# A change to a kernel

A Trainium2 kernel in Tile for eight cores. Each change is traced through the code before it is run; then its result is given, and at the end why.

## The inputs

From the reference program:

~~~python
D_MODEL = 2048
BATCH = 1
SEQ = 512
DEPTH = 1
CHUNK = 64
EPS = 1e-6
MIN_FORGET = 1e-30
A_VAL = 128
A_KEY = 128
A_VW = D_MODEL // 2
A_HEADS = A_VW // A_VAL
A_KW = A_HEADS * A_KEY
B_WIDTH = D_MODEL // 2
B_WINDOWS = (2, 4, 8, 16)
B_GROUPS = len(B_WINDOWS)
B_GW = B_WIDTH // B_GROUPS
IN_SIZES = (A_KW, A_KW, A_VW, A_VW, B_WIDTH, B_WIDTH, D_MODEL, D_MODEL)
IN_COLS = sum(IN_SIZES)
IN_SPLITS = [int(v) for v in np.cumsum(IN_SIZES)[:-1]]
kernel_name = "hybrid_hgrn2_pool_gated_trunk"
_drawn_inputs = setup_float32
def setup_float32(seed: int = 0) -> dict:
    key = jax.random.key(0)
    ks = jax.random.split(key, 16)
    nrm = jax.random.normal
    f32 = jnp.float32
    return {
        "x": nrm(ks[0], (BATCH, SEQ, D_MODEL), f32),
        "c": nrm(ks[1], (BATCH, D_MODEL), f32),
        "w_ada": nrm(ks[2], (DEPTH, D_MODEL, 3 * D_MODEL), f32) * (0.5 * D_MODEL ** -0.5),
        "b_ada": nrm(ks[3], (DEPTH, 3 * D_MODEL), f32) * 0.02,
        "norm_pre": 1.0 + 0.1 * nrm(ks[4], (DEPTH, D_MODEL), f32),
        "norm_post": 1.0 + 0.1 * nrm(ks[5], (DEPTH, D_MODEL), f32),
        "w_in": nrm(ks[6], (DEPTH, D_MODEL, IN_COLS), f32) * D_MODEL ** -0.5,
        "lower_bounds": nrm(ks[7], (DEPTH, A_KW), f32),
        "hgrn_norm": 1.0 + 0.1 * nrm(ks[8], (DEPTH, A_VW), f32),
        "pool_w": nrm(ks[9], (DEPTH, B_GROUPS, B_GW, B_GW), f32) * B_GW ** -0.5,
        "pool_scale": 1.0 + 0.1 * nrm(ks[10], (DEPTH, B_WIDTH), f32),
        "w_proj_a": nrm(ks[11], (DEPTH, A_VW, D_MODEL), f32) * A_VW ** -0.5,
        "w_proj_b": nrm(ks[12], (DEPTH, B_WIDTH, D_MODEL), f32) * B_WIDTH ** -0.5,
        "w_out": nrm(ks[13], (DEPTH, D_MODEL, D_MODEL), f32) * D_MODEL ** -0.5,
    }
def setup_float32(seed=0):
    import zlib
    import numpy as np
    out = dict(_drawn_inputs(seed))
    spreads = {}
    factors = {}
    for name, (base, spread) in spreads.items():
        noise = np.random.default_rng([zlib.crc32(name.encode()), seed]).standard_normal(out[name].shape)
        drawn = base * np.exp(spread * noise) if base else spread * noise
        out[name] = __import__('jax').numpy.asarray(drawn.astype(out[name].dtype))
    for name, factor in factors.items():
        out[name] = (out[name] * factor).astype(out[name].dtype)
    return out
def setup_inputs():
    return {k: jnp.asarray(v).astype(jnp.bfloat16) for k, v in setup_float32(0).items()}
~~~

## The kernel

This version passes the check below.

~~~python
import contextlib
import ml_dtypes
import numpy as np
import concourse.tile as tile
from concourse import bass, mybir
from concourse.masks import make_identity
from concourse.libnrt import PhysicalAddress, logical_to_physical_core_id
from concourse.replica_groups import get_dma_mask_from_physical
BF = mybir.dt.bfloat16
F32 = mybir.dt.float32
U16 = mybir.dt.uint16
A = mybir.AluOpType
AF = mybir.ActivationFunctionType
EPS = 1e-6
MIN_FORGET = 1e-30
GROUPS = [list(range(8))]
WINDOWS = (2, 4, 8, 16)
def input_shard_spec():
    eight = ("core_a", "core_b", "hbm")
    return {
        "x": (None, None, eight),
        "norm_pre": (None, eight),
        "norm_post": (None, eight),
        "hgrn_norm": (None, eight),
        "pool_scale": (None, eight),
    }
def _constants():
    eye = np.eye(128, dtype=np.float32)
    s = np.arange(128)[:, None]
    t = np.arange(128)[None, :]
    def pairs(h):
        return ((s // (2 * h)) == (t // (2 * h))) & (s % (2 * h) < h) & (t % (2 * h) >= h)
    top = (s == t) | pairs(16) | pairs(32) | pairs(64)
    masks = [top, pairs(8), pairs(4), pairs(2), pairs(1)]
    cst = np.concatenate([eye] + [np.tile(m.astype(np.float32), (1, 4)) for m in masks], axis=1)
    bands = []
    for w in WINDOWS:
        d = t - s
        same = ((d >= 0) & (d < w)) / float(w) - eye
        first = ((d >= 0) & (d < w)) / np.minimum(t + 1, w).astype(np.float32) - eye
        prev = (d + 128 < w) / float(w)
        bands.append(np.concatenate([same, prev, first], axis=1))
    return cst.astype(ml_dtypes.bfloat16), np.stack(bands).astype(ml_dtypes.bfloat16)
def kernel(tc: tile.TileContext, ins: dict, outs: list) -> None:
    nc = tc.nc
    V, S, G, T = nc.vector, nc.scalar, nc.gpsimd, nc.tensor
    pid = nc.partition_id()
    out = outs[0][0]
    cst_np, band_np = _constants()
    cst_d = nc.inline_tensor(cst_np, name="cst")
    band_d = nc.inline_tensor(band_np, name="band")
    with (
        tc.sbuf_pool(name="sb", bufs=1) as sb,
        tc.sbuf_pool(name="wk", bufs=2) as wk,
        tc.psum_pool(name="acc", bufs=4) as acc,
        tc.psum_pool(name="aux", bufs=4) as aux,
        tc.manual_schedule(engines={mybir.EngineType.PE, mybir.EngineType.Activation, mybir.EngineType.DVE, mybir.EngineType.Pool, mybir.EngineType.SP}),
    ):
        def st(shape, dt, name, tag=None):
            return sb.tile(shape, dt, name=name, tag=tag or name)
        w_ada = ins["w_ada"][0].rearrange("(k p) n -> p k n", p=128)
        w_in = ins["w_in"][0].rearrange("(k p) n -> p k n", p=128)
        xv = ins["x"][0].rearrange("(a p) n -> p a n", p=128)
        b_ada = ins["b_ada"][0]
        ld = nc.sync.dma_start
        ld_small = nc.gpsimd.dma_start
        rows = st([28, 128], BF, "rows")
        x_own = st([128, 4, 256], BF, "x_own")
        cst = st([128, 128 + 5 * 512], BF, "cst")
        ld(out=x_own[:], in_=xv[:, :, :])
        S.dma_start(out=rows[0:16, :], in_=ins["c"][0].rearrange("(k p) -> k p", p=128))
        ld_small(out=rows[16:18, :], in_=ins["norm_pre"][0].rearrange("(k p) -> k p", p=128))
        ident = cst[:, 0:128]
        make_identity(nc, ident)
        wmt = st([128, 512], BF, "wmt")
        V.memset(wmt[:], 0.0)
        warm = st([128, 2], F32, "warm")
        V.memset(warm[:], 0.0)
        S.activation(warm[:, 1:2], warm[:, 0:1], AF.Sigmoid)
        y_x = [st([128, 8, 256], BF, f"y_x{i}") for i in range(4)]
        V.memset(y_x[0][:, bass.ds(pid, 1), :], 0.0)
        K4 = [slice(4 * j, 4 * j + 4) for j in range(4)]
        K8 = [slice(0, 8), slice(8, 16)]
        wsc = st([128, 16, 256], BF, "wsc", "big_d0")
        for arm in tc.SwitchCoreId([mybir.EngineType.SP], n=128):
            lo = 2048 + arm.logical % 8 * 256
            for ks in K4[:3] + [slice(12, 15), slice(15, 16)]:
                ld(out=wsc[:, ks, :], in_=w_ada[:, ks, lo:lo + 256])
                if ks is K4[0]:
                    ld(out=rows[18:20, :], in_=b_ada[lo:lo + 256].rearrange("(k p) -> k p", p=128))
        hTu = st([128, 4, 16, 128], BF, "hTu", "big_a")
        hmine = st([128, 4, 2, 128], BF, "hmine")
        wsh = st([128, 16, 256], BF, "wsh", "big_d1")
        wg0 = st([128, 16, 256], BF, "wg0")
        wg1 = st([128, 16, 256], BF, "wg1")
        wfq = st([128, 2, 16, 128], BF, "wfq", "big_b")
        wv = st([128, 2, 16, 128], BF, "wv", "big_f")
        wz = st([128, 2, 16, 128], BF, "wz", "big_c")
        ssall = st([128, 8, 4], F32, "ssall")
        shall = st([128, 8, 2], F32, "shall")
        front = contextlib.ExitStack()
        cc = front.enter_context(tc.collective(replica_groups=GROUPS, shared_outs=[ssall[:], shall[:], hTu[:]], sems=6))
        def after(ins, *a, **kw):
            d = ld(*a, **kw)
            tc.add_manual_dep(d.ins, ins.ins.name, mybir.DependencyInfo(mybir.DependencyClass.Sync, mybir.DependencyReason.DATA), reason="load order")
        def gate_cols_src(seg, ks):
            return w_in[:, ks, bass.ds(pid * 256 + seg, 256)]
        def ada_src(seg, ks):
            return w_ada[:, ks, bass.ds(pid * 256 + seg, 256)]
        def mask(m):
            return cst[:, 128 + 512 * m:128 + 512 * (m + 1)]
        mhalf = st([128, 4], F32, "mhalf")
        V.memset(mhalf[:], -0.5)
        ones1 = st([128, 1], BF, "ones1")
        V.memset(ones1[:], 1.0)
        onesb = st([128, 128], BF, "onesb")
        V.memset(onesb[:], 1.0)
        epst = st([128, 1], F32, "epst")
        V.memset(epst[:], EPS)
        Ssuf = st([128, 512], F32, "Ssuf")
        V.memset(Ssuf[:], 1.0)
        def warm_up(n):
            pw_ = acc.tile([128, 512], F32, name="p", tag="acc")
            for _ in range(n):
                T.matmul(pw_[:], wmt[:, 0:128], wmt[:], start=True, stop=True)
        warm_up(5)
        ssx = st([128, 4], F32, "ssx")
        sqj = st([128, 256], F32, "sqj")
        sqk = st([128, 256], F32, "sqk")
        for a in range(4):
            if a % 2:
                ss_ins = S.activation(sqj[:], x_own[:, a, :], AF.Square, accum_out=ssx[:, a:a + 1])
            else:
                V.tensor_tensor_reduce(out=sqk[:], in0=x_own[:, a, :], in1=x_own[:, a, :], scale=1.0, scalar=0.0,
                                                op0=A.mult, op1=A.add, accum_out=ssx[:, a:a + 1])
        for arm in tc.SwitchCoreId([mybir.EngineType.SP], n=128):
            lo = arm.logical % 8 * 256
            for ks in K4[:2] + [slice(8, 11)]:
                after(ss_ins, out=wg0[:, ks, :], in_=w_in[:, ks, 6144 + lo:6400 + lo])
                if ks is K4[1]:
                    ld(out=rows[24:26, :], in_=ins["norm_post"][0].rearrange("(k p) -> k p", p=128))
                    ld(out=rows[26:27, :], in_=ins["hgrn_norm"][:, :])
                    ld(out=rows[27:28, :], in_=ins["pool_scale"][:, :])
            for r0, b0 in ((20, lo), (22, lo + 4096)):
                ld(out=rows[r0:r0 + 2, :], in_=b_ada[b0:b0 + 256].rearrange("(k p) -> k p", p=128))
        prow = aux.tile([128, 1024], BF, name="prow", tag="aux")
        T.transpose(prow[:, 0:16], rows[0:16, :], ident[0:16, 0:16])
        cols = st([128, 28], F32, "cols")
        V.tensor_copy(cols[:, 0:16], prow[:, 0:16])
        csig = st([128, 16], F32, "csig")
        S.activation(csig[:], cols[:, 0:16], AF.Sigmoid)
        cact = st([128, 16], BF, "cact")
        V.tensor_tensor(out=cact[:], in0=cols[:, 0:16], in1=csig[:], op=A.mult)
        S.activation(warm[:, 1:2], epst[:], AF.Abs_reciprocal_sqrt)
        warm_up(4)
        def mod_mms(pm_, w, ks):
            for k in ks:
                for j in range(2):
                    T.matmul(pm_[j][:, 0:1], w[:, k, j * 128:(j + 1) * 128], cact[:, k:k + 1], start=(k == 0), stop=(k == 15))
        sg = [None] * 4
        if True:
            def fsend(n_, dst, src):
                inc = cc.remote_dma_broadcast_einops(dst, src, remote_sem=cc.sems[n_], repeat="R p f -> S p R f")
                cc.wait_inc(cc.sems[n_], inc, acquire=[dst])
            fsend(0, ssall[:], ssx[:])
            rx = st([128, 12], F32, "rx")
            dgx = st([128, 4, 128], BF, "dgx")
            prow = aux.tile([128, 1024], BF, name="prow", tag="aux")
            T.transpose(prow[:, 0:20], rows[0:20, :], ident[0:20, 0:20])
            V.tensor_reduce(out=rx[:, 0:4], in_=ssall[:].rearrange("p r a -> p a r"), axis=mybir.AxisListType.X, op=A.add)
            V.tensor_copy(cols[:, 16:20], prow[:, 16:20])
            S.activation(rx[:, 8:12], rx[:, 0:4], AF.Abs_reciprocal_sqrt, bias=epst[:], scale=1.0 / 2048)
            V.tensor_scalar(cols[:, 18:20], cols[:, 18:20], 1.0, None, op0=A.add)
            V.tensor_tensor(out=cols[:, 19:20], in0=cols[:, 19:20], in1=cols[:, 17:18], op=A.mult)
            def row_scale(a):
                if a == 3:
                    S.activation(dgx[:, a, :], ident, AF.Identity, scale=rx[:, 8 + a:9 + a])
                else:
                    V.tensor_scalar(dgx[:, a, :], ident, rx[:, 8 + a:9 + a], None, op0=A.mult)
            row_scale(0)
            pmod = [aux.tile([128, 512], F32, name="pm_", tag="aux") for _ in range(2)]
            mod_mms(pmod, wsc, range(16))
            pts = [acc.tile([128, 4, 128], F32, name="pt", tag="acc") for _ in range(2)]
            smod = [st([128, 1], F32, f"smod{j}") for j in range(2)]
            def row_tile(a):
                for j in range(2):
                    T.matmul(pts[j][:, a, :], x_own[:, a, j * 128:(j + 1) * 128], dgx[:, a, :], start=True, stop=True)
            def evac(a):
                S.activation(hmine[:, a, 1, :], pts[1][:, a, :], AF.Identity, scale=smod[1][:])
                r = V.tensor_scalar(hmine[:, a, 0, :], pts[0][:, a, :], smod[0][:], None, op0=A.mult)
                fsend(1 + a, hTu[:, a].rearrange("p (r j) f -> p r (j f)", j=2), hmine[:, a].rearrange("p j f -> p (j f)"))
                return r
            row_tile(0)
            pw_ = aux.tile([128, 512], F32, name="pw_", tag="aux")
            def keep_warm(n):
                for _ in range(n):
                    T.matmul(pw_[:], wmt[:, 0:128], wmt[:], start=True, stop=True)
            keep_warm(4)
            V.tensor_scalar(smod[0][:], pmod[0][:, 0:1], cols[:, 18:19], cols[:, 16:17], op0=A.add, op1=A.mult)
            S.activation(smod[1][:], pmod[1][:, 0:1], AF.Identity, scale=cols[:, 17:18], bias=cols[:, 19:20])
            first_ins = evac(0)
            for a in range(1, 4):
                row_scale(a)
            for a in range(1, 4):
                row_tile(a)
            for a in range(1, 4):
                V.memset(y_x[a][:], 0.0)
                evac_ins = evac(a)
            after(first_ins, out=wg0[:, 11:16, :], in_=gate_cols_src(6144, slice(11, 16)))
            after(evac_ins, out=wg1[:, K4[0], :], in_=gate_cols_src(8192, K4[0]))
            for kh in K8:
                after(evac_ins, out=wsh[:, kh, :], in_=ada_src(0, kh))
            after(evac_ins, out=wg1[:, K4[1], :], in_=gate_cols_src(8192, K4[1]))
            for j in range(2):
                after(evac_ins, out=wfq[:, 0, K4[j], :], in_=w_in[:, K4[j], bass.ds(pid * 128 + 1024, 128)])
            V.memset(y_x[0][:], 0.0)
            S.activation(warm[:, 1:2], warm[:, 0:1], AF.Sigmoid)
            keep_warm(5)
            prow = aux.tile([128, 1024], BF, name="prow", tag="aux")
            T.transpose(prow[:, 0:28], rows[:], ident[0:28, 0:28])
            V.tensor_copy(cols[:, 20:28], prow[:, 20:28])
            pg = [acc.tile([128, 512], F32, name="p", tag="acc") for _ in range(4)]
            for a, ks in ((0, range(11)), (0, range(11, 16)), (1, range(16)), (2, range(16)), (3, range(16))):
                for j in range(2):
                    for k in ks:
                        T.matmul(pg[j][:, a * 128:(a + 1) * 128], wg0[:, k, j * 128:(j + 1) * 128], hTu[:, a, k, :], start=(k == 0), stop=(k == 15))
            def gate_early(j, ks):
                for k in ks:
                    T.matmul(pg[j][:].rearrange("p (a f) -> p a f", a=4), wg1[:, k, (j - 2) * 128:(j - 1) * 128], hTu[:, :, k, :],
                             start=(k == 0), stop=False)
            EARLY = (16, 16, 7, 4)
            gate_early(2, range(4))
            pmod = [aux.tile([128, 512], F32, name="pm_", tag="aux") for _ in range(2)]
            mod_mms(pmod, wsh, range(16))
            mshift = st([128, 2], F32, "mshift")
            for j in range(2):
                shift_ins = V.tensor_tensor(out=mshift[:, j:j + 1], in0=pmod[j][:, 0:1], in1=cols[:, 20 + j:21 + j], op=A.add)
            fsend(5, shall[:], mshift[:])
            gate_early(3, range(EARLY[3]))
            gate_early(2, range(4, EARLY[2]))
            hT = st([128, 16, 512], BF, "hT", "big_e")
            shb = st([128, 16], BF, "shb")
            for k in range(16):
                if k == 3:
                    V.tensor_copy(shb[:], shall[:].rearrange("p r j -> p (r j)"))
                ho, hi, sh = hT[:, k, :].rearrange("p (a f) -> p a f", a=4), hTu[:, :, k, :], shall[:, k // 2, k % 2:k % 2 + 1]
                if k % 3 == 1:
                    S.activation(ho, hi, AF.Identity, bias=sh)
                else:
                    V.tensor_scalar(ho, hi, sh, None, op0=A.add)
        front.close()
        def late(*a, **kw):
            after(shift_ins, *a, **kw)
        for j in range(2, 4):
            late(out=wfq[:, 0, K4[j], :], in_=w_in[:, K4[j], bass.ds(pid * 128 + 1024, 128)])
        for kh in K8:
            late(out=wfq[:, 1, kh, :], in_=w_in[:, kh, bass.ds(pid * 128, 128)])
        late(out=wv[:, 1, :, :], in_=w_in[:, :, bass.ds(pid * 128 + 4096, 128)])
        late(out=wv[:, 0, :, :], in_=w_in[:, :, bass.ds(pid * 128 + 2048, 128)])
        grp = pid // 2
        band = st([128, 384], BF, "band")
        late(out=band[:], in_=band_d[bass.ds(grp, 1), :, :].rearrange("a p n -> p (a n)"))
        for kh in K8:
            late(out=wz[:, 0, kh, :], in_=w_in[:, kh, bass.ds(pid * 128 + 5120, 128)])
        late(out=cst[:, 128:], in_=cst_d[:, 128:])
        pw = st([128, 2, 128], BF, "pw")
        pool_w = ins["pool_w"][0].rearrange("g c d -> (g c) d")
        for a in range(2):
            late(out=pw[:, a, :], in_=pool_w[bass.ds(grp * 256 + a * 128, 128), bass.ds((pid % 2) * 128, 128)])
        for kh in K8:
            late(out=wz[:, 1, kh, :], in_=w_in[:, kh, bass.ds(pid * 128 + 3072, 128)])
        late(out=wg1[:, K8[1], :], in_=gate_cols_src(8192, K8[1]))
        wpa = st([128, 8, 256], BF, "wpa")
        wpb = st([128, 8, 256], BF, "wpb")
        wo = st([128, 16, 256], BF, "wo", "big_f")
        wgate = st([128, 16, 256], BF, "wgate", "big_b")
        ya = st([128, 512], BF, "ya")
        yb = st([128, 512], BF, "yb")
        y_all = st([128, 2, 8, 512], BF, "y_all", "big_a")
        ya_all = y_all[:, 0]
        yb_all = y_all[:, 1]
        pool_all = st([128, 8, 512], BF, "pool_all")
        def proj_cols(w, off=0):
            p = acc.tile([128, 512], F32, name="p", tag="acc")
            for k in range(16):
                T.matmul(p[:], w[:, k, off:off + 128], hT[:, k, :], start=(k == 0), stop=(k == 15))
            return p
        with tc.collective(replica_groups=GROUPS, shared_outs=[pool_all[:], y_all[:]], sems=3) as ycc:
            def send(n_, dst, src):
                inc = ycc.remote_dma_broadcast_einops(dst, src, remote_sem=ycc.sems[n_], repeat="R p f -> S p R f")
                ycc.wait_inc(ycc.sems[n_], inc, acquire=[dst])
            pf = aux.tile([128, 512], F32, name="pf", tag="aux")
            def f_part(ks):
                for k in ks:
                    T.matmul(pf[:], wfq[:, 0, k, :], hT[:, k, :], start=(k == 0), stop=(k == 15))
            f_part(range(8))
            pgb = aux.tile([128, 512], F32, name="pgb", tag="aux")
            for j in range(4):
                w_ = wg0 if j < 2 else wg1
                for k in range(EARLY[j]):
                    T.matmul(pgb[:, j:j + 1], w_[:, k, (j % 2) * 128:(j % 2 + 1) * 128], shb[:, k:k + 1],
                             start=(k == 0 and j == 0), stop=(k == EARLY[j] - 1), skip_group_check=True)
            gbias = st([128, 4], F32, "gbias")
            V.tensor_copy(gbias[:], pgb[:, 0:4])
            for j in range(2):
                sg[j] = st([128, 512], BF, f"sgate{j}")
                S.activation(sg[j][:], pg[j][:], AF.Sigmoid, bias=gbias[:, j:j + 1])
            f_part(range(8, 16))
            sf = st([128, 512], F32, "sf")
            kk_ = st([128, 512], F32, "kk_")
            S.activation(sf[:], pf[:], AF.Sigmoid)
            S.activation(kk_[:], pf[:], AF.Sigmoid, scale=-1.0)
            F = st([128, 512], F32, "F")
            P = st([128, 512], F32, "P")
            V.tensor_scalar(F[:], sf[:], MIN_FORGET, None, op0=A.max)
            V.tensor_scalar(P[:], sf[:], MIN_FORGET, None, op0=A.max)
            tots = [F]
            for lv in range(7):
                tv = tots[-1][:].rearrange("p (b two) -> p b two", two=2)
                ntot = st([128, 256 >> lv], F32, f"tot{lv}")
                V.tensor_tensor(out=ntot[:], in0=tv[:, :, 0], in1=tv[:, :, 1], op=A.mult)
                tots.append(ntot)
            pq = proj_cols(wfq[:, 1])
            sq = wk.tile([128, 512], F32, name="sq", tag="sg")
            S.activation(sq[:], pq[:], AF.Sigmoid)
            q = st([128, 512], F32, "q")
            V.tensor_tensor(out=q[:], in0=pq[:], in1=sq[:], op=A.mult)
            vt = st([128, 2, 4, 128], BF, "vt")
            for w_ in (1, 0):
                p = acc.tile([128, 512], F32, name="p", tag="acc")
                for i in range(4):
                    for k in range(16):
                        T.matmul(p[:, i * 128:(i + 1) * 128], hT[:, k, i * 128:(i + 1) * 128], wv[:, w_, k, :], start=(k == 0), stop=(k == 15))
                S.copy(vt[:, w_], p[:].rearrange("p (i f) -> p i f", i=4))
            QK = []
            for lv in range(7):
                h = 1 << lv
                nb = 512 // (2 * h)
                def v4(t):
                    return t[:].rearrange("p (b two h) -> p b two h", two=2, h=h)
                qk = st([128, 512], BF, f"qk{lv}")
                QK.append(qk)
                tv = tots[lv][:].rearrange("p (b two) -> p b two", two=2)
                G.tensor_tensor(out=v4(qk)[:, :, 0, :], in0=v4(kk_)[:, :, 0, :], in1=v4(Ssuf)[:, :, 0, :], op=A.mult)
                V.tensor_tensor(out=v4(qk)[:, :, 1, :], in0=v4(q)[:, :, 1, :], in1=v4(P)[:, :, 1, :], op=A.mult)
                G.tensor_tensor(out=v4(Ssuf)[:, :, 0, :], in0=v4(Ssuf)[:, :, 0, :],
                                in1=tv[:, :, 1:2].broadcast_to([128, nb, h]), op=A.mult)
                V.tensor_tensor(out=v4(P)[:, :, 1, :], in0=v4(P)[:, :, 1, :],
                                in1=tv[:, :, 0:1].broadcast_to([128, nb, h]), op=A.mult)
            tot = tots[7]
            qP = st([128, 512], BF, "qP")
            kS = st([128, 512], BF, "kS")
            qb = st([128, 512], BF, "qb")
            kb = st([128, 512], BF, "kb")
            V.tensor_copy(qb[:], q[:])
            S.copy(kb[:], kk_[:])
            V.tensor_tensor(out=qP[:], in0=q[:], in1=P[:], op=A.mult)
            G.tensor_tensor(out=kS[:], in0=kk_[:], in1=Ssuf[:], op=A.mult)
            pooled = st([128, 512], BF, "pooled")
            pp = aux.tile([128, 512], F32, name="pp", tag="aux")
            for i in range(4):
                o_ = pp[:, i * 128:(i + 1) * 128]
                T.matmul(o_, vt[:, 1, i, :], band[:, 256:384] if i == 0 else band[:, 0:128], start=True, stop=True)
                if i:
                    T.matmul(o_[:, 0:16], vt[:, 1, i - 1, :], band[:, 128:144], start=False, stop=True, skip_group_check=True)
            pooled_ins = V.tensor_copy(pooled[:], pp[:])
            send(0, pool_all[:], pooled[:])
            after(pooled_ins, out=wpb[:], in_=ins["w_proj_b"][0].rearrange("(k p) n -> p k n", p=128)[:, :, bass.ds(pid * 256, 256)])
            after(pooled_ins, out=wpa[:], in_=ins["w_proj_a"][0].rearrange("(k p) n -> p k n", p=128)[:, :, bass.ds(pid * 256, 256)])
            for kh in K8:
                after(pooled_ins, out=wo[:, kh, :], in_=ins["w_out"][0].rearrange("(k p) n -> p k n", p=128)[:, kh, bass.ds(pid * 256, 256)])
            pzb = acc.tile([128, 512], F32, name="p", tag="acc")
            def zb_part(ks):
                for k in ks:
                    T.matmul(pzb[:], wz[:, 0, k, :], hT[:, k, :], start=(k == 0), stop=(k == 15))
            zb_part(range(4))
            pk = aux.tile([128, 1024], BF, name="pk", tag="aux")
            for c in range(3):
                T.transpose(pk[:, c * 128:(c + 1) * 128], kS[:, c * 128:(c + 1) * 128], ident)
            kST = st([128, 384], BF, "kST")
            S.copy(kST[:], pk[:, 0:384])
            sc = st([128, 512], BF, "sc")
            ps = aux.tile([128, 512], F32, name="ps", tag="aux")
            for c in range(4):
                b = c * 128
                T.matmul(ps[:, b:b + 128], kb[:, b:b + 128], qb[:, b:b + 128], start=True, stop=True)
            for lv in (4, 5, 6):
                h = 1 << lv
                for b in range(0, 512, 128):
                    for o in range(0, 128, 2 * h):
                        T.matmul(ps[o:o + h, b + o + h:b + o + 2 * h], QK[lv][:, b + o:b + o + h],
                                 QK[lv][:, b + o + h:b + o + 2 * h], start=True, stop=True, tile_position=(0, o))
            V.tensor_tensor(out=sc[:], in0=ps[:], in1=mask(0), op=A.mult)
            pu = acc.tile([128, 512], F32, name="p", tag="acc")
            for c in range(3):
                T.matmul(pu[:, c * 128:(c + 1) * 128], kST[:, c * 128:(c + 1) * 128], vt[:, 0, c, :], start=True, stop=True)
            pus = st([128, 384], F32, "pus")
            S.copy(pus[:], pu[:, 0:384])
            for m, lv in ((1, 3), (2, 2), (3, 1), (4, 0)):
                ps = aux.tile([128, 512], F32, name="ps", tag="aux")
                def late_half(t):
                    return t.rearrange("p (x two h) -> p x two h", two=2, h=1 << lv)[:, :, 1, :]
                if m == 4:
                    zb_part(range(4, 6))
                for c in range(4):
                    cs = slice(c * 128, c * 128 + 128)
                    T.matmul(late_half(ps[:, cs]), QK[lv][:, cs], late_half(QK[lv][:, cs]), start=True, stop=True)
                V.copy_predicated(late_half(sc[:]), late_half(mask(m).bitcast(U16)), late_half(ps[:]))
            zb_part(range(6, 16))
            mine2 = st([128, 2, 512], BF, "mine2")
            V.tensor_copy(mine2[:], pool_all[:, bass.ds(grp * 2, 2), :])
            szb = wk.tile([128, 512], F32, name="szb", tag="sg")
            S.activation(szb[:], pzb[:], AF.Sigmoid)
            state = st([128, 3, 128], F32, "state")
            stb = st([128, 3, 128], BF, "stb")
            V.tensor_copy(state[:, 0, :], pus[:, 0:128])
            for c in (1, 2):
                V.scalar_tensor_tensor(out=state[:, c, :], in0=state[:, c - 1, :], scalar=tot[:, c:c + 1],
                                       in1=pus[:, c * 128:(c + 1) * 128], op0=A.mult, op1=A.add)
            V.tensor_copy(stb[:], state[:])
            zb = st([128, 512], F32, "zb")
            V.tensor_tensor(out=zb[:], in0=pzb[:], in1=szb[:], op=A.mult)
            pm = aux.tile([128, 512], F32, name="pm", tag="aux")
            for a in range(2):
                T.matmul(pm[:], pw[:, a, :], mine2[:, a, :], start=(a == 0), stop=(a == 1))
            pza = [acc.tile([128, 512], F32, name="p", tag="acc") for _ in range(2)]
            def za_part(n0, n1):
                for n in range(n0, n1):
                    h_, k = n // 16, n % 16
                    hs = slice(h_ * 256, h_ * 256 + 256)
                    T.matmul(pza[h_][:, 0:256], wz[:, 1, k, :], hT[:, k, hs], start=(k == 0), stop=(k == 15))
            za_part(0, 6)
            po = aux.tile([128, 512], F32, name="po", tag="aux")
            for c in range(4):
                b = c * 128
                T.matmul(po[:, b:b + 128], vt[:, 0, c, :], sc[:, b:b + 128], start=True, stop=(c == 0))
                if c:
                    T.matmul(po[:, b:b + 128], stb[:, c - 1, :], qP[:, b:b + 128], start=False, stop=True)
            yb_ins = V.scalar_tensor_tensor(out=yb[:], in0=pm[:], scalar=cols[:, 27:28], in1=zb[:], op0=A.mult, op1=A.mult)
            send(1, yb_all, yb[:])
            za_part(6, 14)
            osq = st([128, 512], BF, "osq")
            S.activation(osq[:], po[:], AF.Square)
            pn = aux.tile([128, 512], F32, name="pn", tag="aux")
            for c in range(4):
                T.matmul(pn[:, c:c + 1], osq[:, c * 128:(c + 1) * 128], ones1[:], start=True, stop=True)
            ro = st([128, 8], F32, "ro")
            V.tensor_scalar(ro[:, 0:4], pn[:, 0:4], 1.0 / 128, EPS, op0=A.mult, op1=A.add)
            G.tensor_tensor(out=ro[:, 4:8], in0=ro[:, 0:4], in1=mhalf[:], op=A.pow)
            dg = st([128, 4, 128], BF, "dg")
            for c in range(4):
                V.tensor_scalar(dg[:, c, :], ident, ro[:, 4 + c:5 + c], None, op0=A.mult)
            za_part(14, 32)
            pr = aux.tile([128, 512], F32, name="pr", tag="aux")
            T.matmul(pr[:], onesb[:], dg[:].rearrange("p c t -> p (c t)"), start=True, stop=True)
            sza = wk.tile([128, 512], F32, name="sza", tag="sg")
            zo = st([128, 512], F32, "zo")
            for h_ in range(2):
                hs = slice(h_ * 256, h_ * 256 + 256)
                S.activation(sza[:, hs], pza[h_][:, 0:256], AF.Sigmoid)
                V.tensor_tensor(out=zo[:, hs], in0=pza[h_][:, 0:256], in1=sza[:, hs], op=A.mult)
                V.scalar_tensor_tensor(out=zo[:, hs], in0=po[:, hs], scalar=cols[:, 26:27], in1=zo[:, hs], op0=A.mult, op1=A.mult)
                V.tensor_tensor(out=ya[:, hs], in0=pr[:, hs], in1=zo[:, hs], op=A.mult)
            send(2, ya_all, ya[:])
            for j in (2, 3):
                for k in range(EARLY[j], 16):
                    T.matmul(pg[j][:], wg1[:, k, (j - 2) * 128:(j - 1) * 128], hT[:, k, :], start=False, stop=(k == 15))
                sg[j] = st([128, 512], BF, f"sgate{j}")
                g3_ins = S.activation(sg[j][:], pg[j][:], AF.Sigmoid, bias=gbias[:, j:j + 1])
            after(g3_ins, out=wgate[:], in_=w_ada[:, :, bass.ds(pid * 256 + 4096, 256)])
            S.activation(warm[:, 1:2], epst[:], AF.Abs_reciprocal_sqrt)
        mgx0 = st([128, 8, 2, 256], BF, "mgx0", "big_d0")
        mgx1 = st([128, 8, 2, 256], BF, "mgx1", "big_d1")
        mg_all = [mgx0[:], mgx1[:]]
        mg = [st([128, 2, 256], BF, "mg0"), st([128, 2, 256], BF, "mg1")]
        ssg = st([128, 4, 8, 2], F32, "ssg")
        sso = st([128, 4, 2], F32, "sso")
        with tc.collective(replica_groups=GROUPS, shared_outs=[mgx0[:], mgx1[:], ssg[:]] + [t[:] for t in y_x], sems=13) as cc:
            def send2(n_, dst, src, pat, **kw):
                inc = cc.remote_dma_broadcast_einops(dst, src, remote_sem=cc.sems[n_], repeat=pat, **kw)
                cc.wait_inc(cc.sems[n_], inc, acquire=[dst])
            for part, (t0, t1) in enumerate(((0, 256), (256, 512))):
                m1 = []
                for j in range(2):
                    pb = acc.tile([128, 512], F32, name="p", tag="acc")
                    for k in range(8):
                        T.matmul(pb[:, 0:256], wpb[:, k, j * 128:(j + 1) * 128], yb_all[:, k, t0:t1], start=(k == 0), stop=(k == 7))
                    m1.append(wk.tile([128, 256], BF, name="m1"))
                    V.tensor_tensor(out=m1[j][:], in0=pb[:, 0:256], in1=sg[2 + j][:, t0:t1], op=A.mult)
                for j in range(2):
                    pa = acc.tile([128, 512], F32, name="p", tag="acc")
                    for k in range(8):
                        T.matmul(pa[:, 0:256], wpa[:, k, j * 128:(j + 1) * 128], ya_all[:, k, t0:t1], start=(k == 0), stop=(k == 7))
                    m2 = wk.tile([128, 256], BF, name="m2")
                    V.tensor_tensor(out=m2[:], in0=pa[:, 0:256], in1=sg[j][:, t0:t1], op=A.mult)
                    V.tensor_tensor(out=mg[part][:, j, :], in0=m1[j][:], in1=m2[:], op=A.add)
                send2(part, mg_all[part], mg[part][:], "R p j f -> S p R j f")
            pgc = aux.tile([128, 512], F32, name="pgc", tag="aux")
            for j in range(2):
                for k in range(16):
                    T.matmul(pgc[:, j:j + 1], wgate[:, k, j * 128:(j + 1) * 128], cact[:, k:k + 1],
                             start=(k == 0 and j == 0), stop=(k == 15), skip_group_check=True)
            gpc = st([128, 2], F32, "gpc")
            V.tensor_tensor(out=gpc[:], in0=pgc[:, 0:2], in1=cols[:, 22:24], op=A.add)
            V.tensor_tensor(out=gpc[:], in0=gpc[:], in1=cols[:, 24:26], op=A.mult)
            gdg = st([128, 2, 128], BF, "gdg")
            for j in range(2):
                V.tensor_scalar(gdg[:, j, :], ident, gpc[:, j:j + 1], None, op0=A.mult)
            pgr = aux.tile([128, 512], F32, name="pgr", tag="aux")
            gp = st([128, 256], F32, "gp")
            fin = st([128, 16], F32, "fin")
            ogs = []
            def engines(src, dst):
                bits = [e for e in range(16) if get_dma_mask_from_physical(src.phys, dst.phys) >> e & 1]
                return sum(1 << e for e in bits[:8])
            def to_rank0(i):
                pieces = ((slice(0, 128), 6 + i),) if i < 3 else ((slice(0, 64), 9), (slice(64, 128), 10))
                for arm in tc.SwitchCoreId([mybir.EngineType.Pool, mybir.EngineType.SP], n=128):
                    r = arm.logical % 8
                    if r == 0:
                        peers = [PhysicalAddress.from_phys(logical_to_physical_core_id(arm.logical + q_, arm.node_id_4), node_id=arm.node_id_4)
                                 for q_ in range(1, 8)]
                        n_ = sum(bin(engines(peer, arm.pa)).count("1") for peer in peers)
                        for ps_, sem in pieces:
                            cc.wait_inc(cc.sems[sem], n_, acquire=[y_x[i][ps_]])
                            nc.sync.dma_start(out=out[i * 128 + ps_.start:i * 128 + ps_.stop, :], in_=y_x[i][ps_].rearrange("p r f -> p (r f)"))
                    else:
                        root = PhysicalAddress.from_phys(logical_to_physical_core_id(arm.logical - r, arm.node_id_4), node_id=arm.node_id_4)
                        mask_ = engines(arm.pa, root)
                        for ps_, sem in pieces:
                            cc.remote_dma(y_x[i][ps_, r, :], y_x[i][ps_, r, :], remote_sem=cc.sems[sem], local_sem=cc.sems[11],
                                          pid=root.pnc, routing_id=root.rid, dma_engine_mask=mask_)
                        if i == 3:
                            cc.wait_inc(cc.sems[11], 5 * bin(mask_).count("1"), acquire_for_writing=[t[:] for t in y_x], block_collective=True)
            def finish(i):
                V.tensor_reduce(out=fin[:, i:i + 1], in_=ssg[:, i], axis=mybir.AxisListType.XY, op=A.add)
                S.activation(fin[:, 8 + i:9 + i], fin[:, i:i + 1], AF.Abs_reciprocal_sqrt, bias=epst[:], scale=1.0 / 2048)
                V.scalar_tensor_tensor(out=y_x[i][:, bass.ds(pid, 1), :], in0=ogs[i][:].unsqueeze(1), scalar=fin[:, 8 + i:9 + i],
                                       in1=x_own[:, i, :].unsqueeze(1), op0=A.mult, op1=A.add)
            for i in range(4):
                src, lo = mg_all[i // 2], (i % 2) * 128
                p = [acc.tile([128, 512], F32, name="p", tag="acc") for _ in range(2)]
                halves = ((slice(0, 192), p[0][:, 0:192]), (slice(192, 256), p[1][:, 0:64]))
                for cs, ph in halves:
                    for k in range(16):
                        T.matmul(ph, src[:, k // 2, k % 2, lo:lo + 128], wo[:, k, cs], start=(k == 0), stop=(k == 15))
                    if i == 0 and cs.start == 0:
                        T.matmul(pgr[:, 0:256], onesb[:], gdg[:].rearrange("p j f -> p (j f)"), start=True, stop=True)
                        S.copy(gp[:], pgr[:, 0:256])
                junk = wk.tile([128, 256], BF, name="junk")
                if i:
                    finish(i - 1)
                if i > 1:
                    to_rank0(i - 1)
                for n_, (cs, ph) in enumerate(halves):
                    S.activation(junk[:, cs], ph, AF.Square, accum_out=sso[:, i, n_:n_ + 1])
                send2(2 + i, ssg[:, i], sso[:, i], "R p f -> S p R f", local_sem=cc.sems[12])
                if i == 1:
                    to_rank0(0)
                ogs.append(wk.tile([128, 256], F32, name="og"))
                for cs, ph in halves:
                    V.tensor_tensor(out=ogs[i][:, cs], in0=ph, in1=gp[:, cs], op=A.mult)
            finish(3)
            to_rank0(3)
            cc.wait_inc(cc.sems[12], 4 * G.remote_dma_broadcast_local_sem_inc, acquire_for_writing=[sso[:]], block_collective=True)
~~~

## The check

Each version is built for the chip and then run in the instruction-level simulator with its race detector on. The run must end, and the outputs must be finite and agree with the reference within bounds. A version can fail by a data race, a semaphore race, a deadlock, NaN or inf, wrong values, a read of memory that it has not written, or a refusal by the build. The simulator fills memory that was never written with NaN and refuses most reads of bytes that still belong to an earlier tile. Tile gives a tile its slot at its first write; tiles of one tag take their slots in the order in which the code first writes them, while other ready work may be reordered; a deadlock over slots is found when the kernel is built.

## Change 1, to the kernel above

~~~diff
--- before.py
+++ after.py
@@ -64,7 +64,8 @@
         b_ada = ins["b_ada"][0]
         ld = nc.sync.dma_start
         ld_small = nc.gpsimd.dma_start
-        rows = st([28, 128], BF, "rows")
+        rows = st([22, 128], BF, "rows")
+        brow = st([3, 256], BF, "brow")
         x_own = st([128, 4, 256], BF, "x_own")
         cst = st([128, 128 + 5 * 512], BF, "cst")
         ld(out=x_own[:], in_=xv[:, :, :])
@@ -87,7 +88,7 @@
             for ks in K4[:3] + [slice(12, 15), slice(15, 16)]:
                 ld(out=wsc[:, ks, :], in_=w_ada[:, ks, lo:lo + 256])
                 if ks is K4[0]:
-                    ld(out=rows[18:20, :], in_=b_ada[lo:lo + 256].rearrange("(k p) -> k p", p=128))
+                    ld(out=brow[:], in_=b_ada.rearrange("(s n) -> s n", s=3)[:, lo - 2048:lo - 1792])
         hTu = st([128, 4, 16, 128], BF, "hTu", "big_a")
         hmine = st([128, 4, 2, 128], BF, "hmine")
         wsh = st([128, 16, 256], BF, "wsh", "big_d1")
@@ -137,15 +138,12 @@
             lo = arm.logical % 8 * 256
             for ks in K4[:2] + [slice(8, 11)]:
                 after(ss_ins, out=wg0[:, ks, :], in_=w_in[:, ks, 6144 + lo:6400 + lo])
-                if ks is K4[1]:
-                    ld(out=rows[24:26, :], in_=ins["norm_post"][0].rearrange("(k p) -> k p", p=128))
-                    ld(out=rows[26:27, :], in_=ins["hgrn_norm"][:, :])
-                    ld(out=rows[27:28, :], in_=ins["pool_scale"][:, :])
-            for r0, b0 in ((20, lo), (22, lo + 4096)):
-                ld(out=rows[r0:r0 + 2, :], in_=b_ada[b0:b0 + 256].rearrange("(k p) -> k p", p=128))
+            ld(out=rows[18:20, :], in_=ins["norm_post"][0].rearrange("(k p) -> k p", p=128))
+            ld(out=rows[20:21, :], in_=ins["hgrn_norm"][:, :])
+            ld(out=rows[21:22, :], in_=ins["pool_scale"][:, :])
         prow = aux.tile([128, 1024], BF, name="prow", tag="aux")
         T.transpose(prow[:, 0:16], rows[0:16, :], ident[0:16, 0:16])
-        cols = st([128, 28], F32, "cols")
+        cols = st([128, 22], F32, "cols")
         V.tensor_copy(cols[:, 0:16], prow[:, 0:16])
         csig = st([128, 16], F32, "csig")
         S.activation(csig[:], cols[:, 0:16], AF.Sigmoid)
@@ -166,12 +164,16 @@
             rx = st([128, 12], F32, "rx")
             dgx = st([128, 4, 128], BF, "dgx")
             prow = aux.tile([128, 1024], BF, name="prow", tag="aux")
-            T.transpose(prow[:, 0:20], rows[0:20, :], ident[0:20, 0:20])
+            T.transpose(prow[:, 0:18], rows[0:18, :], ident[0:18, 0:18])
+            for j in range(2):
+                T.transpose(prow[:, 32 + 32 * j:35 + 32 * j], brow[:, j * 128:(j + 1) * 128], ident[0:3, 0:3])
             V.tensor_reduce(out=rx[:, 0:4], in_=ssall[:].rearrange("p r a -> p a r"), axis=mybir.AxisListType.X, op=A.add)
-            V.tensor_copy(cols[:, 16:20], prow[:, 16:20])
+            V.tensor_copy(cols[:, 16:18], prow[:, 16:18])
+            bcol = st([128, 2, 3], F32, "bcol")
+            V.tensor_copy(bcol[:], prow[:, 32:96].rearrange("p (j f) -> p j f", j=2)[:, :, 0:3])
             S.activation(rx[:, 8:12], rx[:, 0:4], AF.Abs_reciprocal_sqrt, bias=epst[:], scale=1.0 / 2048)
-            V.tensor_scalar(cols[:, 18:20], cols[:, 18:20], 1.0, None, op0=A.add)
-            V.tensor_tensor(out=cols[:, 19:20], in0=cols[:, 19:20], in1=cols[:, 17:18], op=A.mult)
+            V.tensor_scalar(bcol[:, :, 1], bcol[:, :, 1], 1.0, None, op0=A.add)
+            V.tensor_tensor(out=bcol[:, 1, 1:2], in0=bcol[:, 1, 1:2], in1=cols[:, 17:18], op=A.mult)
             def row_scale(a):
                 if a == 3:
                     S.activation(dgx[:, a, :], ident, AF.Identity, scale=rx[:, 8 + a:9 + a])
@@ -196,8 +198,8 @@
                 for _ in range(n):
                     T.matmul(pw_[:], wmt[:, 0:128], wmt[:], start=True, stop=True)
             keep_warm(4)
-            V.tensor_scalar(smod[0][:], pmod[0][:, 0:1], cols[:, 18:19], cols[:, 16:17], op0=A.add, op1=A.mult)
-            S.activation(smod[1][:], pmod[1][:, 0:1], AF.Identity, scale=cols[:, 17:18], bias=cols[:, 19:20])
+            V.tensor_scalar(smod[0][:], pmod[0][:, 0:1], bcol[:, 0, 1:2], cols[:, 16:17], op0=A.add, op1=A.mult)
+            S.activation(smod[1][:], pmod[1][:, 0:1], AF.Identity, scale=cols[:, 17:18], bias=bcol[:, 1, 1:2])
             first_ins = evac(0)
             for a in range(1, 4):
                 row_scale(a)
@@ -217,8 +219,8 @@
             S.activation(warm[:, 1:2], warm[:, 0:1], AF.Sigmoid)
             keep_warm(5)
             prow = aux.tile([128, 1024], BF, name="prow", tag="aux")
-            T.transpose(prow[:, 0:28], rows[:], ident[0:28, 0:28])
-            V.tensor_copy(cols[:, 20:28], prow[:, 20:28])
+            T.transpose(prow[:, 0:22], rows[:], ident[0:22, 0:22])
+            V.tensor_copy(cols[:, 18:22], prow[:, 18:22])
             pg = [acc.tile([128, 512], F32, name="p", tag="acc") for _ in range(4)]
             for a, ks in ((0, range(11)), (0, range(11, 16)), (1, range(16)), (2, range(16)), (3, range(16))):
                 for j in range(2):
@@ -234,7 +236,7 @@
             mod_mms(pmod, wsh, range(16))
             mshift = st([128, 2], F32, "mshift")
             for j in range(2):
-                shift_ins = V.tensor_tensor(out=mshift[:, j:j + 1], in0=pmod[j][:, 0:1], in1=cols[:, 20 + j:21 + j], op=A.add)
+                shift_ins = V.tensor_tensor(out=mshift[:, j:j + 1], in0=pmod[j][:, 0:1], in1=bcol[:, j, 0:1], op=A.add)
             fsend(5, shall[:], mshift[:])
             gate_early(3, range(EARLY[3]))
             gate_early(2, range(4, EARLY[2]))
@@ -436,7 +438,7 @@
                 T.matmul(po[:, b:b + 128], vt[:, 0, c, :], sc[:, b:b + 128], start=True, stop=(c == 0))
                 if c:
                     T.matmul(po[:, b:b + 128], stb[:, c - 1, :], qP[:, b:b + 128], start=False, stop=True)
-            yb_ins = V.scalar_tensor_tensor(out=yb[:], in0=pm[:], scalar=cols[:, 27:28], in1=zb[:], op0=A.mult, op1=A.mult)
+            yb_ins = V.scalar_tensor_tensor(out=yb[:], in0=pm[:], scalar=cols[:, 21:22], in1=zb[:], op0=A.mult, op1=A.mult)
             send(1, yb_all, yb[:])
             za_part(6, 14)
             osq = st([128, 512], BF, "osq")
@@ -459,7 +461,7 @@
                 hs = slice(h_ * 256, h_ * 256 + 256)
                 S.activation(sza[:, hs], pza[h_][:, 0:256], AF.Sigmoid)
                 V.tensor_tensor(out=zo[:, hs], in0=pza[h_][:, 0:256], in1=sza[:, hs], op=A.mult)
-                V.scalar_tensor_tensor(out=zo[:, hs], in0=po[:, hs], scalar=cols[:, 26:27], in1=zo[:, hs], op0=A.mult, op1=A.mult)
+                V.scalar_tensor_tensor(out=zo[:, hs], in0=po[:, hs], scalar=cols[:, 20:21], in1=zo[:, hs], op0=A.mult, op1=A.mult)
                 V.tensor_tensor(out=ya[:, hs], in0=pr[:, hs], in1=zo[:, hs], op=A.mult)
             send(2, ya_all, ya[:])
             for j in (2, 3):
@@ -501,8 +503,8 @@
                     T.matmul(pgc[:, j:j + 1], wgate[:, k, j * 128:(j + 1) * 128], cact[:, k:k + 1],
                              start=(k == 0 and j == 0), stop=(k == 15), skip_group_check=True)
             gpc = st([128, 2], F32, "gpc")
-            V.tensor_tensor(out=gpc[:], in0=pgc[:, 0:2], in1=cols[:, 22:24], op=A.add)
-            V.tensor_tensor(out=gpc[:], in0=gpc[:], in1=cols[:, 24:26], op=A.mult)
+            V.tensor_tensor(out=gpc[:], in0=pgc[:, 0:2], in1=bcol[:, :, 2], op=A.add)
+            V.tensor_tensor(out=gpc[:], in0=gpc[:], in1=cols[:, 18:20], op=A.mult)
             gdg = st([128, 2, 128], BF, "gdg")
             for j in range(2):
                 V.tensor_scalar(gdg[:, j, :], ident, gpc[:, j:j + 1], None, op0=A.mult)
~~~

### Trace

1. The diff, hunk by hunk:
- `rows` goes from 28 to 22 partitions, and `brow` [3, 256] BF is new.
- The `rows[18:20]` load of `b_ada` becomes one strided load into `brow`.
- `norm_post`, `hgrn_norm` and `pool_scale` go to rows 18:20, 20 and 21, after the `ks` loop. The loads into rows 20:24 are gone. `cols` is now [128, 22].
- The second transpose narrows to 18 rows. Two transposes of `brow` are added at `prow` columns 32 and 64, in the same bank. `bcol` [128, 2, 3] F32 is new, with its copy and the two updates.
- `smod` takes its operands from `bcol`. The third transpose covers 22 rows and `cols[:, 18:22]` is copied.
- `mshift` reads `bcol[:, j, 0:1]`, `yb` reads `cols` 21, `zo` reads `cols` 20, and `gpc` reads `bcol[:, :, 2]` and `cols[:, 18:20]`.
- No semaphore or pool tag of the collectives changes.

2. Source of `brow`. `b_ada` is `ins["b_ada"][0]`, of 3 * 2048 = 6144 elements, and is absent from `input_shard_spec`, so it is whole. Split with s=3 it is [3, 2048]. In that arm `lo = 2048 + arm.logical % 8 * 256`, so the slice is [256r, 256r + 256). Rank 0 reads 0:256, rank 3 reads 768:1024, rank 7 reads 1792:2048, all in bounds.
Row 0 is `b_ada[256r:]`, the former rows 20:22. Row 1 is `b_ada[2048+256r:]`, the former rows 18:20. Row 2 is `b_ada[4096+256r:]`, the former rows 22:24. Shift, scale and gate are all present. The destination has 3 partitions of 512 contiguous bytes, all written by one DMA.

3. Rows coverage. Rows 0:16 come from `c`, 16:18 from `norm_pre`, 18:20 from `norm_post` (a 256-wide shard, two rows of 128). Row 20 comes from `hgrn_norm` and row 21 from `pool_scale` (1024 / 8 = 128 each). All 22 are loaded. Does any transpose read a row before its load in the code? The first reads 0:16, the second 0:18, and the third, `rows[:]`, comes well after the second `SwitchCoreId` block. Every read follows its write, and Tile supplies the semaphore.

4. Could the moved loads be caught in a cycle on SP? They sit behind `after(ss_ins, ...)` loads, and `ss_ins` reads only `x_own[:, 3]`, whose load was issued before. The removed loads carried no `after` of their own. Nothing in that chain depends on `rows[18:22]`.

5. The new transposes. The input is `brow[:, j*128:(j+1)*128]`, [3, 128] bf16 at partition 0. The identity is `ident[0:3, 0:3]`, written by `make_identity`. The output is [128, 3] bf16, so dtypes match and the contraction is 3. For j=0 the columns are 32:35, for j=1 they are 64:67.
The count is odd, which no earlier transpose had. The Trainium skill's PSUM page says a 2-byte transpose writes pairs as 4-byte words, and a lone last slot is paired with zero. Do the zeros destroy anything? The starts are bytes 64 and 128, both multiples of 4. Elements 0 and 1 fill one word. Element 2 goes in the low half of the next word, with zero landing in column 35 or 67. `prow[:, 32:96]` split with j=2 gives f=32, and `[:, :, 0:3]` reads 32..34 and 64..66. Neither zeroed column is read, and columns 0:18 lie far off.

6. Do the later transposes spoil `prow[:, 0:18]`? The same page says such a transpose clears the bank's bits and leaves data alone. Nothing accumulates in this bank, so columns 16:18 survive.
A PE write against a DVE read of one bank is the next concern: `V.tensor_copy(cols[:, 16:18], prow[:, 16:18])` follows all three transposes in the code. Tile serializes same-bank accesses of two engines, so both copies wait for the last PE write, and the next user of the slot waits for their release. `prow` is 1024 bf16 elements, one 2 KiB bank, and column 96 is inside.

7. `bcol` values. The copy fills all 6 elements: `bcol[:, j, s]` is row s of `brow` at offset 128j. `V.tensor_scalar(bcol[:, :, 1], ...)` adds 1 to the two scale elements, stride 3, in place on identical addresses. Then `bcol[:, 1, 1:2]` is multiplied by `cols[:, 17:18]`, which was copied on DVE shortly before. These data dependences on DVE get Tile's waits.
`smod[0]` = (pmod0 + 1 + b0) * norm_pre0. `smod[1]` = pmod1 * norm_pre1 + (1 + b1) * norm_pre1. These equal the former expressions. In `smod[0]` both pointer scalars are F32 [128, 1]. The ScalarE bias `bcol[:, 1, 1:2]` is [128, 1], F32, at a 4-byte multiple.

8. `mshift`: `bcol[:, j, 0:1]` is [128, 1] against `pmod[j][:, 0:1]`. Element 0 is untouched by the +1, matching the old unmodified shift bias. `gpc`: `bcol[:, :, 2]` is [128, 2] with stride 3, against `pgc[:, 0:2]`. Element j is the gate bias of half j, as the old columns 22:24 were. The PSUM input is only one of the two. The multiply by `cols[:, 18:20]` takes `norm_post`.

9. Is any stale column index left? After the diff, `cols` is read at 0:16, 16:17, 17:18, 18:20, 20:21 and 21:22, all under 22. Column 20 holds `hgrn_norm`, used with `po`; column 21 holds `pool_scale`, used with `pm`. The old 18:20 scale bias has no remaining reader. The write of `cols[:, 18:22]` from the third transpose has even count 22 and comes before the first read of those columns.

10. Space. `rows` keeps 256 bytes per partition. `brow` adds 512, `bcol` adds 24 and `cols` loses 24. A rough sum of the tiles gives about 201,000 bytes against about 212,800, so around 12,000 remain. PSUM tags and slots are unchanged; the third `prow` still takes an `aux` slot in the same order.

11. Weighing. No hunk leaves an unwritten read, a wrong index or a lost wait. The riskiest new access is the odd-count transpose of `brow` into the shared `prow` bank. The line `prow[:, 32:96].rearrange("p (j f) -> p j f", j=2)[:, :, 0:3]` closes it, since it skips the zeroed halves. The Trainium skill describes the odd count as running, not as refused. The forecast is that the version passes.

Verdict before the run: it passes the check (chance of passing: 91 in 100).

### Result

The version passed the check.

## Why change 1 passed

A near version read memory that it had not written, or went out of bounds:

~~~text
concourse.bass_interp.WorkerFailure: Worker process crashed during simulation: 1 (exit code 1), 2 (exit code 1), 3 (exit code 1), 4 (exit code 1), 5 (exit code 1), 6 (exit code 1), 7 (exit code 1), 8 (exit code 1)
Worker 1 raised ValueError: rows_115: access pattern [[256, 3], [1, 256]] at element offset 2304, with 2-byte elements, spans bytes [0, 512) of each partition, counted from the tensor's first byte there, but the tensor's bytes there are [0, 256). On trn2 a run past the end does not wrap into the next partition: it lands on whatever is allocated after the tensor in the same one. Keep the access inside the tensor, or allocate one tensor that covers the whole range
[cut]
~~~

From that version to this one (the hunks that bear on the fault; 7 others are left out):

~~~diff
--- before.py
+++ after.py
@@ -65,5 +65,6 @@
         ld = nc.sync.dma_start
         ld_small = nc.gpsimd.dma_start
-        rows = st([28, 128], BF, "rows")
+        rows = st([22, 128], BF, "rows")
+        brow = st([3, 256], BF, "brow")
         x_own = st([128, 4, 256], BF, "x_own")
         cst = st([128, 128 + 5 * 512], BF, "cst")
@@ -88,6 +89,5 @@
                 ld(out=wsc[:, ks, :], in_=w_ada[:, ks, lo:lo + 256])
                 if ks is K4[0]:
-                    ld(out=rows[18:24, :].rearrange("(s k) p -> s k p", s=3),
-                       in_=b_ada.rearrange("(s n) -> s n", s=3)[:, lo - 2048:lo - 1792].rearrange("s (k p) -> s k p", p=128))
+                    ld(out=brow[:], in_=b_ada.rearrange("(s n) -> s n", s=3)[:, lo - 2048:lo - 1792])
         hTu = st([128, 4, 16, 128], BF, "hTu", "big_a")
         hmine = st([128, 4, 2, 128], BF, "hmine")
@@ -165,10 +165,14 @@
             dgx = st([128, 4, 128], BF, "dgx")
             prow = aux.tile([128, 1024], BF, name="prow", tag="aux")
-            T.transpose(prow[:, 0:24], rows[0:24, :], ident[0:24, 0:24])
+            T.transpose(prow[:, 0:18], rows[0:18, :], ident[0:18, 0:18])
+            for j in range(2):
+                T.transpose(prow[:, 32 + 32 * j:35 + 32 * j], brow[:, j * 128:(j + 1) * 128], ident[0:3, 0:3])
             V.tensor_reduce(out=rx[:, 0:4], in_=ssall[:].rearrange("p r a -> p a r"), axis=mybir.AxisListType.X, op=A.add)
-            V.tensor_copy(cols[:, 16:24], prow[:, 16:24])
+            V.tensor_copy(cols[:, 16:18], prow[:, 16:18])
+            bcol = st([128, 2, 3], F32, "bcol")
+            V.tensor_copy(bcol[:], prow[:, 32:96].rearrange("p (j f) -> p j f", j=2)[:, :, 0:3])
             S.activation(rx[:, 8:12], rx[:, 0:4], AF.Abs_reciprocal_sqrt, bias=epst[:], scale=1.0 / 2048)
-            V.tensor_scalar(cols[:, 20:22], cols[:, 20:22], 1.0, None, op0=A.add)
-            V.tensor_tensor(out=cols[:, 21:22], in0=cols[:, 21:22], in1=cols[:, 17:18], op=A.mult)
+            V.tensor_scalar(bcol[:, :, 1], bcol[:, :, 1], 1.0, None, op0=A.add)
+            V.tensor_tensor(out=bcol[:, 1, 1:2], in0=bcol[:, 1, 1:2], in1=cols[:, 17:18], op=A.mult)
             def row_scale(a):
                 if a == 3:
~~~

The three bias segments of `b_ada` now arrive in one DMA, and the risk lay in where that DMA puts them. In the near version the destination was `rows[18:24, :].rearrange("(s k) p -> s k p", s=3)`. Its dim 0 steps two rows, and the inner k and p merge into one run of 256 elements.

The message prints exactly that: `[[256, 3], [1, 256]] at element offset 2304`, which is 18 * 128. Each run spans bytes [0, 512) of a partition, but `rows` holds 128 bf16 elements, 256 bytes, there. The second half does not move on to the next partition. The message states this rule, and the skill's SBUF and DMA pages say the same of a run past the row's end, measured on trn2.

Here `brow = st([3, 256], BF, "brow")` makes each partition's row 512 bytes, and `ld(out=brow[:], ...)` fills one whole row per segment, so no inner step has to reach another partition. The split into halves moves to the PE: `brow[:, j * 128:(j + 1) * 128]` is transposed once per j.

The odd count of three rows pairs the last slot with a zero, in column 35 or 67. The read `prow[:, 32:96]...[:, :, 0:3]` skips both.

The trace in hindsight. Step 2 decided it: "The destination has 3 partitions of 512 contiguous bytes", so the run fits its row. Steps 5 and 8 carry the layout through to the readers. Recounted: source slices up to 1792:2048 of 2048, `rows` rows 16 + 2 + 2 + 1 + 1 = 22, zeroed columns 35 and 67, and reads 32..34 and 64..66. "No earlier transpose had" an odd count holds: the old counts were 16, 20 and 28 for `prow`, and 128 for the transposes of `kS` into `pk`.

Step 10's total of about 201,000 bytes is a rough sum, but the pass settles that the space suffices. The pass also settles, in the simulator only, the odd-count transposes and the stride-3 reads of `bcol`. On a chip these are not run.

To carry over. When several DMAs into SBUF rows are merged into one, check that only dim 0 of the destination steps partitions and that each inner run fits the bytes the tile has in one partition.
